# A change to a kernel

A Trainium2 kernel in raw Bass. Each change is traced through the code before it is run; then its result is given, and at the end why.

## The inputs

From the reference program:

~~~python
D_MODEL = 1024
BATCH = 1
SEQ = 512
DEPTH = 2
DEC_BATCH = 8
DEC_SEQ = 4
PAST_LEN = 256
PAGE_SIZE = 128
HEAD_DIM = 64
N_HEADS_A = 6
N_KV_A = 2
N_HEADS_B = 6
N_IDX_HEADS = 4
IDX_DIM = 64
TOPK_MAX = 256
POOL_WINDOWS = (2, 4, 8, 16)
N_POOL_GROUPS = 4
POOL_GROUP_DIM = 64
POOL_STATE = 15
WIDTH_A = N_HEADS_A * HEAD_DIM
WIDTH_KV_A = N_KV_A * HEAD_DIM
WIDTH_B = N_HEADS_B * HEAD_DIM
WIDTH_C = N_POOL_GROUPS * POOL_GROUP_DIM
MIX_WIDTH = WIDTH_A + WIDTH_B + WIDTH_C
IN_SPLITS = (WIDTH_A, WIDTH_KV_A, WIDTH_KV_A, N_IDX_HEADS * IDX_DIM, IDX_DIM, N_IDX_HEADS, WIDTH_B, WIDTH_B, WIDTH_B, WIDTH_C)
IN_WIDTH = sum(IN_SPLITS)
D_FF = 2816
CONV_WIDTH = 3
PLE_DIM = 256
ROPE_THETA = 10000.0
Q_BLOCK = 128
EPS = 1e-6
kernel_name = 'hybrid_dsa_stickbreak_pool_decoder_step'
~~~

The reference program's inputs, by name, type and shape:

~~~text
x_prompt: float32 [1, 512, 1024]
x_sample: float32 [8, 4, 1024]
cache_a_k: float32 [2, 20, 128, 2, 64]
cache_a_v: float32 [2, 20, 128, 2, 64]
cache_idx_k: float32 [2, 20, 128, 64]
cache_b_k: float32 [2, 20, 128, 6, 64]
cache_b_v: float32 [2, 20, 128, 6, 64]
state_pool: float32 [2, 8, 15, 256]
state_conv: float32 [2, 8, 2, 2816]
page_table: int32 [8, 2]
p_prompt: float32 [2, 1, 512, 256]
p_sample: float32 [2, 8, 4, 256]
g_attn: float32 [2, 1024]
w_in: float32 [2, 1024, 2372]
g_q_a: float32 [2, 64]
g_k_a: float32 [2, 64]
w_pool: float32 [2, 4, 64, 64]
pool_scale: float32 [2, 256]
w_out: float32 [2, 1024, 1024]
g_ffn: float32 [2, 1024]
w_up: float32 [2, 1024, 5632]
conv_w: float32 [2, 3, 2816]
conv_b: float32 [2, 2816]
w_down: float32 [2, 2816, 1024]
g_ple: float32 [2, 1024]
w_ple_gate: float32 [2, 1024, 1024]
w_ple_proj: float32 [2, 256, 1024]
~~~

## The kernel

This version passes the check below. Parts that the changes do not touch are left out, as marked.

~~~python
from contextlib import ExitStack
import concourse.bass as bass
import numpy as np
from concourse import mybir
F32 = mybir.dt.float32
F32R = mybir.dt.float32r
BF16 = mybir.dt.bfloat16
I32 = mybir.dt.int32
ALU = mybir.AluOpType
ACT = mybir.ActivationFunctionType
AX = mybir.AxisListType
P = 128
D = 1024
KD = D // P
LAYERS = 2
TP = 512
NB = 8
NS = 4
TS = NB * NS
T = TP + TS
# ... lines 21 to 23 left out
NPAGES = NB * PAST // PAGE
NPOOL = NPAGES * 5 // 4
HD = 64
DFF = 2816
KF = DFF // P
# ... lines 29 to 35 left out
U_IN, U_F, U_OUT, U_UP, U_DOWN, U_PROJ, U_GATE = 0, 12, 20, 28, 72, 96, 98
UNITS = 106
RAW, SPLIT = 4, 2
# ... lines 39 to 57 left out
F_QA, F_KA, F_QI, F_KI, F_QB, F_KB = 0, 3, 4, 6, 7, 10
# ... lines 59 to 68 left out
        for half in range(2):
# ... lines 70 to 106 left out
def build(nc, t_in, t_out):
    ctx = ExitStack()
    with ctx:
# ... lines 110 to 116 left out
        con_bf = sb("con_bf", [P, 4, P], BF16)
# ... lines 118 to 126 left out
        aH = sb("aH", [P, KD, T], F32R, whole)
        aL = sb("aL", [P, KD, T], F32R, whole)
        att = ExitStack()
        featT = sb("featT", [P, 13, T], F32, att)
# ... lines 131 to 135 left out
        relu_s = sb("relu_s", [P, 2, TP], F32, part)
# ... lines 137 to 189 left out
        o_s = sb("o_s", [P, 2, 512], F32, late_dec)
        late_dec.close()
        KT = sb("KT", [P, 8, 512], F32, dec)
# ... lines 193 to 220 left out
        st_tok = sb("st_tok", [2 * NB, DFF], F32, act_low)
# ... lines 222 to 229 left out
        stT = sb("stT", [P, KF, 2 * NB], F32, ffn)
# ... lines 231 to 237 left out
        ps = ctx.enter_context(nc.psum_tensor("ps", [P, 8, 512], F32))
# ... lines 239 to 249 left out
        w_hi, w_lo, w_used = sg("w_hi", UNITS), sg("w_lo", UNITS), sg("w_used", UNITS)
# ... lines 251 to 255 left out
        p_mm, p_ev = sg("p_mm", 12), sg("p_ev", 15)
# ... lines 257 to 259 left out
        t_mm, t_ev = sg("t_mm", 10), sg("t_ev", 10)
        f_ev, bk_tr, bk_ev = sg("f_ev", 6), sg("bk_tr", 5), sg("bk_ev", 5)
# ... lines 262 to 267 left out
        b_z, b_ln, b_max = sg("b_z", 6), sg("b_ln", 6), sg("b_max", 6)
        b_tri, b_exp, b_o, b_cp, b_hi, b_lo = sg("b_tri", 6), sg("b_exp", 6), sg("b_o", 6), sg("b_cp", 2), sg("b_hi", 3), sg("b_lo", 3)
        i_mm, i_relu, i_sc, i_diag, sel_ok = sg("i_mm", 12), sg("i_relu", 12), sg("i_sc", 12), sg("i_diag", 3), sg("sel_ok", 3)
        q_mm, q_max, q_exp, q_norm = sg("q_mm", 12), sg("q_max", 12), sg("q_exp", 24), sg("q_norm", 24)
        pt_mm, pt_ev, o_mm, o_hi, o_lo = sg("pt_mm", 24), sg("pt_ev", 24), sg("o_mm", 4), sg("o_hi", 4), sg("o_lo", 4)
# ... lines 273 to 277 left out
        kt_mm, kt_ev, kq_mm = sg("kt_mm", NPAGES), sg("kt_ev", NPAGES), sg("kq_mm", 4)
# ... lines 279 to 281 left out
        d_zs, d_zt, d_o, d_oc, d_ot = sg("d_zs", 2), sg("d_zt", 1), sg("d_o", 2), sg("d_oc", 2), sg("d_ot", 1)
        d_hi, d_lo = sg("d_hi", 4), sg("d_lo", 4)
        st_ld, st_tr, st_ev, g_zero = sg("st_ld", 16), sg("st_tr", 1), sg("st_ev", 1), sg("g_zero", 1)
# ... lines 285 to 292 left out
        ident = con[:, C_ID:C_ID + P]
        ntri, nones, mean = con[:, C_NTRI:C_NTRI + P], con[:, C_NONE:C_NONE + P], con[:, C_ONE:C_ONE + P]
        eps, one = con[:, C_EPS:C_EPS + 1], con[:, C_1:C_1 + 1]
        id_bf, bb_bf, ba_bf = con_bf[:, 0, :], con_bf[:, 1, :], con_bf[:, 2, :]
        def hold(eng):
            eng.sem_inc(held, 1)
        DOWN_BANK = [0, 4, 6, 4]
        SUM_BANK = [6, 6, 2]
        PP_BANK, PROJ_BANK = [2, 3, 1], [0, 4, 6]
# ... lines 302 to 308 stand in the diff
            return ap2.rearrange("p (h n) -> p h n", h=2)
        def psh(b):
# ... lines 311 to 315 left out
        def normed(i):
            return (aH, aL) if i % 3 == 0 else (bH, bL)
# ... lines 318 to 336 left out
        def bz(h, i, c0=0, n=None):
            b, o = divmod(BOFF[i], 512)
            n = BN[i] - c0 if n is None else n
            return ps[:, 3 * (h % 2) + b, o + c0:o + c0 + n]
# ... lines 341 to 349 left out
        def k_page(pg):
            if pg == 0:
                return dcon[:, 0:512]
            if pg == 1:
                return r_all[:, 0:512]
            if pg < 8:
                return featT[:, F_QB + pg - 2, 0:TP]
            return KPe[:, pg - 8, :] if pg < 13 else KPa[:, pg - 13, :]
# ... lines 358 to 360 left out
        def v_page(pg):
            if pg < 4:
                return VP[:, pg, :]
            return V[:, pg - 4, :] if pg < 8 else k_page(pg - 8)
        def decode_outputs(of):
            got = []
# ... lines 367 to 377 stand in the diff
        def _(sp):
            sp.dma_start(con[:], t_in["con"]).then_inc(con_ld, 16)
# ... lines 380 to 384 left out
            for l in range(LAYERS):
# ... lines 386 to 390 left out
                sp.dma_start(raw[V_CW:V_CW + 3 * KF, :], t_in["conv_w"][L, :, :].rearrange("o j (k p) -> (o j k) p", p=P)).then_inc(vec_ld, 16)
            for l in range(LAYERS):
                L = bass.ds(l, 1)
                def at(s, n):
                    return l * per_layer[s.name] + n
                def load_unit(u, i=0, per_turn=0):
                    sp.wait_ge(w_lo, at(w_lo, u + i * per_turn + 1))
# ... lines 398 to 433 left out
                    for to, of in src:
                        sp.dma_start(to, of).then_inc(w_ld[slot], 16)
# ... lines 436 to 445 left out
                sp.dma_start(pst_tok[0:NB * 15, :], t_in["state_pool"][L].rearrange("o b r c -> (o b r) c")).then_inc(lay_ld, 16)
# ... lines 447 to 533 left out
        def _(pool):
            for l in range(LAYERS):
                L = bass.ds(l, 1)
                steps = Steps(l, POOL_STEPS)
                def at(s, n):
                    return l * per_layer[s.name] + n
# ... lines 540 to 549 left out
                def add_square(i, k):
                    of = squares(i)[:, :]
# ... lines 552 to 672 left out
                with pool.Fori(0, KF // 2) as i:
                    for slot in range(2):
# ... lines 675 to 678 left out
                        pool.tensor_copy(g_s[:, :, 0:2], stT[:, bass.ds(f, 1), :].rearrange("p o (b s) -> p (o b) s", s=2)).then_inc(g_pre, 1)
# ... lines 680 to 687 left out
                        pool.tensor_tensor(Cr[:, slot, TP:T].rearrange("p (b s) -> p b s", s=NS),
                                           Cv[:, slot, TP:].rearrange("p (b s) -> p b s", s=6)[:, :, 2:6],
                                           r_all[:, TP:T].rearrange("p (b s) -> p b s", s=NS), ALU.mult).then_inc(s_r, 1)
                pool.wait_ge(v_mul, at(v_mul, KF + 2))
# ... lines 692 to 695 left out
                if l + 1 < LAYERS:
                    pool.wait_ge(w_used, at(w_used, SPLIT + U_PROJ))
# ... lines 698 to 712 left out
        def _(act):
            for l in range(LAYERS):
                steps = Steps(l, ACT_STEPS)
                def at(s, n):
                    return l * per_layer[s.name] + n
                def copy(out, in_, scale=1.0):
                    return act.activation(out, in_, ACT.Copy, scale=scale)
                def split(u, i=0, per_turn=0):
                    n = u + i * per_turn
                    slot = raw_slot(l, u)
                    act.wait_ge(w_ld[slot], (per_turn // RAW * 16) * i + ld_value(l, u))
                    act.wait_ge(w_used, at(w_used, n + 1))
# ... lines 725 to 728 left out
                def norm_block(i, k):
                    act.wait_ge(h_new, at(h_new, 8 * i + k + 1))
                    copy(normed(i)[0][:, k, :], hT[:, k, :], gain(i, l, k)).then_inc(a_hi, 1)
# ... lines 732 to 750 left out
                if l == 0:
                    act.wait_ge(vec_tr, 1)
                    for q in range(LAYERS):
                        ins = copy(vecT[q][:, :], ps[:, 2 + q, 0:NV])
# ... lines 755 to 760 left out
                def relu(t, e0, e1):
                    for e in range(e0, e1):
                        n = 4 * (t - 1) + e
# ... lines 764 to 770 stand in the diff
                    f0, nb = CH_BLOCKS[c]
                    act.wait_ge(t_mm, at(t_mm, g + 1))
                    copy(featT[:, f0:f0 + nb, P * t:P * t + n],
                         ps[:, 7, 0:nb * P].rearrange("p (b q) -> p b q", q=P)[:, :, 0:n]).then_inc(t_ev, 1)
                def leave(c, t):
# ... lines 776 to 778 left out
                    else:
                        act.wait_ge(w_used, at(w_used, 4 * c + 3 + SPLIT + 1))
# ... lines 781 to 791 left out
                    ins.then_inc(p_ev, 1)
# ... lines 793 to 834 left out
                def stick_exp(h):
                    act.wait_ge(b_z, at(b_z, h + 1))
# ... lines 837 to 841 left out
                def stick_weights(h):
# ... lines 843 to 845 left out
                    act.activation(Ab[:, h % 2, :], bz_all(h), ACT.Exp).then_inc(b_exp, 1)
                def out_copy(q):
                    act.wait_ge(b_o, at(b_o, 2 * q + 2))
                    copy(o_raw[:, q, :], ps[:, 5, :]).then_inc(b_cp, 1)
                def keys_back(t):
                    act.wait_ge(bk_tr, at(bk_tr, t + 1))
                    copy(kb_tok[0:TOKW[t], t, :], ps[0:TOKW[t], 6 + t % 2, 0:384]).then_inc(bk_ev, 1)
                for q in range(3):
# ... lines 854 to 867 left out
                    else:
                        for p in range(2):
                            copy(aH[:, 3 + p, 0:TP], o_raw[:, p, :]).then_inc(b_hi, 1)
# ... lines 871 to 876 left out
                copy(aH[:, 5, 0:TP], ps[:, 5, :]).then_inc(b_hi, 1)
# ... lines 878 to 889 left out
                def a_turned(u):
                    t, j = u // 3, u % 3
                    for n in range(2):
# ... lines 893 to 896 left out
                        copy(probT[:, 0:t + 1, n, j, :], ps[:, TURN_BANK[m % 3], 0:P * (t + 1)].rearrange("p (b q) -> p b q", q=P)).then_inc(pt_ev, 1)
                def a_hi_out(t):
                    act.wait_ge(o_mm, at(o_mm, t + 1))
                    copy(aH[:, 0:3, P * t:P * t + P], ps[:, 4, 0:384].rearrange("p (j q) -> p j q", q=P)).then_inc(o_hi, 1)
# ... lines 901 to 907 left out
                for q in range(2):
                    act.wait_ge(ik_mm, at(ik_mm, q + 1))
                    copy(KTi[:, 4 * q:4 * q + 4, :], ps[:, q, :].rearrange("p (b n) -> p b n", n=P)).then_inc(ik_ev, 1)
                a_turned(11)
                act.wait_ge(ik_sc, at(ik_sc, 1))
                act.activation(rel_d[:, 0:P], ps[:, 6, 0:P], ACT.Relu, scale=0.125)
                act.activation(rel_d[:, P:KEYS_S], ps[:, 7, 0:KEYS_S - P], ACT.Relu, scale=0.125).then_inc(d_relu, 1)
                a_hi_out(3)
                for m in range(2):
                    act.wait_ge(y_mm, at(y_mm, m + 1))
                    act.activation(halves(aH[:, 6 + m, :]), psh(2 * m), ACT.Copy, scale=vec(l, V_PS + m)).then_inc(y_hi, 1)
                for q in range(NPAGES):
# ... lines 920 to 926 stand in the diff
                act.wait_ge(d_zt, at(d_zt, 1))
                act.activation(L_d[:, :], ps[:, 4, 0:384], ACT.Exp).then_inc(act_step, steps.step())
# ... lines 929 to 937 left out
                act.activation(A_d[:, 0:384], ps[:, 4, 0:384], ACT.Exp)
                act.activation(A_n[:, 0:192], ps[0:TS, 5, 0:192], ACT.Exp).then_inc(d_A, 1)
# ... lines 940 to 953 stand in the diff
                root(1)
                def ffn(slot, f, k, uo, i=0, per_turn=0):
# ... lines 956 to 965 left out
                    copy(act_at(actH, f), a_tmp[:, slot, :]).then_inc(f_hi, 1)
# ... lines 967 to 986 left out
                for q in range(2):
                    for mm in range(4):
# ... lines 989 to 991 left out
                        else:
                            act.wait_ge(w_used, at(w_used, U_PROJ + q + SPLIT + 1))
                        copy(halves(projT[:, m, :]), psh(PROJ_BANK[m % 3])).then_inc(pr_ev, 1)
# ... lines 995 to 1008 left out
        def _(dve):
            dve.sem_inc(w_lo, RAW)
# ... lines 1011 to 1025 left out
            dve.tensor_copy(con_bf[:, 2, :], mask[:, P:2 * P]).then_inc(con_cast, 1)
            for l in range(LAYERS):
                steps = Steps(l, DVE_STEPS)
                def at(s, n):
                    return l * per_layer[s.name] + n
                def split(u, i=0, per_turn=0):
# ... lines 1032 to 1035 left out
                    ins.then_inc(w_lo, 1)
# ... lines 1037 to 1062 left out
                def rotate(t, heads, parts):
# ... lines 1064 to 1074 left out
                    dve.tensor_tensor(b[:, :, 32:64], x[:, :, 0:32], sn[:, :, 32:64].to_broadcast([n, heads, 32]), ALU.mult).then_inc(dve_step, steps.step())
# ... lines 1076 to 1087 left out
                def index(t):
                    n = TOKW[t]
                    dve.wait_ge(p_ev, at(p_ev, 5 + t + 1))
                    dve.wait_ge(t_mm, at(t_mm, t + 1))
                    dve.tensor_scalar(wi[0:n, t, :], x_tok[0:n, t, 320:324], 0.5, None, ALU.mult)
                    rotate(t, 5, [(r_tok[0:n, t, 0:320], 0, 320, False), (r_tok[0:n, t, 320:384], 256, 320, False)])
                def weigh(t, e0, e1):
                    W = P * (t + 1)
                    sc = score_of(t)
                    for e in range(e0, e1):
                        n = 4 * (t - 1) + e
                        dve.wait_ge(i_relu, at(i_relu, n + 1))
                        if e == 0:
                            ins = dve.tensor_scalar(sc, relu_s[:, n % 2, 0:W], wi[:, t, 0:1], None, ALU.mult)
                        else:
                            dve.wait_ge(i_sc, at(i_sc, n))
                            ins = dve.scalar_tensor_tensor(sc, relu_s[:, n % 2, 0:W], wi[:, t, e:e + 1], sc, ALU.mult, ALU.add)
                        ins.then_inc(i_sc, 1)
                def select(t, r0, r1):
                    sc = score_of(t)
                    if r0 == r1:
                        return
                    if r0 == 0:
                        dve.wait_ge(i_diag, at(i_diag, t))
                    hold(dve)
                    for _ in range(r0, r1):
                        dve.max(m8[:, :], sc).then_inc(dve_step, steps.step())
                        dve.wait_ge(dve_step, steps.value())
                        hold(dve)
                        dve.match_replace(sc, m8[:, :], sc, TAKEN).then_inc(dve_step, steps.step())
                        dve.wait_ge(dve_step, steps.value())
                        hold(dve)
                    if r1 == ROUNDS:
                        dve.tensor_scalar(bias_of(t), sc, CUT, NEG, ALU.is_gt, ALU.mult).then_inc(sel_ok, 1)
                def feature_out(n):
                    dve.wait_ge(w_used, at(w_used, U_F + n + SPLIT + 1))
                    b = F_BANK[n]
                    if n < 6:
                        blk = (F_QB if n % 2 == 0 else F_KB) + n // 2
                        dve.scalar_tensor_tensor(halves(featT[:, blk, :]), psh(b), 0.125 if n % 2 == 0 else 1.0,
                                                 halves(r_all[:, :]), ALU.mult, ALU.mult).then_inc(f_ev, 1)
# ... lines 1129 to 1134 left out
                    dve.tensor_tensor(u_s[:, m, :, 15:19], ps[:, b + 1, TP - HALF:HALF].rearrange("p (b s) -> p b s", s=NS),
                                      r_all[:, TP:T].rearrange("p (b s) -> p b s", s=NS), ALU.mult).then_inc(u_ev, 1)
# ... lines 1137 to 1155 left out
                index(0)
                split(10)
                index(1)
                split(11)
                index(2)
                index(3)
# ... lines 1162 to 1181 stand in the diff
                    dve.scalar_tensor_tensor(Lb[:, h % 2, :], Lb[:, h % 2, :], 44.0, bz_all(h), ALU.min, ALU.max).then_inc(b_max, 1)
# ... lines 1183 to 1207 stand in the diff
                split(21)
                dve.wait_ge(u_ev, at(u_ev, 2))
                dve.wait_ge(ph_ev, at(ph_ev, 1))
                for m in range(2):
                    ins = dve.tensor_copy(u_c[:, m, :].rearrange("p (b r) -> p b r", r=15), u_s[:, m, :, NS:])
                ins.then_inc(u_cp, 1)
# ... lines 1214 to 1220 stand in the diff
                    if u >= 2:
                        dve.wait_ge(q_exp, at(q_exp, 2 * u - 2))
                    dve.tensor_reduce(stat[:, s, 0, :], ps[:, SOFT_BANK[s]:SOFT_BANK[s] + 2, 0:P * (t + 1)], AX.X, ALU.max).then_inc(dve_step, steps.step())
# ... lines 1224 to 1235 left out
                def a_low(t):
                    cols = slice(P * t, P * t + P)
                    dve.wait_ge(o_hi, at(o_hi, t + 1))
                    lo(aL[:, 0:3, cols], ps[:, 4, 0:384].rearrange("p (j q) -> p j q", q=P), aH[:, 0:3, cols]).then_inc(o_lo, 1)
# ... lines 1240 to 1251 left out
                lo(aL[:, 5, 0:TP], ps[:, 5, :], aH[:, 5, 0:TP]).then_inc(b_lo, 1)
                dve.wait_ge(uo_tr, at(uo_tr, 1))
                dve.tensor_copy(u_tok[0:NB * 15, 0:256], ps[0:NB * 15, 7, 0:256])
                dve.tensor_copy(u_tok[0:15, 256:512], ps[0:15, 7, 256:512]).then_inc(uo_ev, 1)
                row_max(0)
                row_max(1)
                for u in range(12):
# ... lines 1259 to 1267 stand in the diff
                dve.memset(sco_d[:, KEYS_S:], PADDED)
                dve.wait_ge(d_relu, at(d_relu, 1))
                dve.tensor_scalar(rel_d[:, :], rel_d[:, :], wic[:, 0:1], None, ALU.mult).then_inc(d_rel, 1)
                a_low(3)
                for m in range(2):
                    dve.wait_ge(y_hi, at(y_hi, m + 1))
                    dve.scalar_tensor_tensor(halves(aL[:, 6 + m, :]), psh(2 * m), vec(l, V_PS + m), halves(aH[:, 6 + m, :]).bitcast(F32),
# ... lines 1275 to 1310 left out
                for n, ((out, of), (hi, _)) in enumerate(zip(decode_outputs(aL), decode_outputs(aH))):
                    dve.wait_ge(d_hi, at(d_hi, n + 1))
                    lo(out, of, hi).then_inc(d_lo, 1)
                for m in range(KD):
                    split(U_OUT + m + 2)
                    dve.wait_ge(w_used, at(w_used, U_OUT + m + SPLIT + 1))
# ... lines 1317 to 1321 left out
                def ffn(slot, f, uo, i):
# ... lines 1323 to 1325 left out
                    dve.wait_ge(w_used, at(w_used, 2 * f + U_UP + SPLIT + 1))
# ... lines 1327 to 1329 left out
                    dve.tensor_tensor(g_s[:, :, 2:6], ps[:, b + 1, TP - HALF:HALF].rearrange("p (b s) -> p b s", s=NS),
                                      r_all[:, TP:T].rearrange("p (b s) -> p b s", s=NS), ALU.mult).then_inc(g_ev, 1)
# ... lines 1332 to 1344 left out
                    dve.wait_ge(w_used, at(w_used, 2 * f + U_UP + 1 + SPLIT + 1))
# ... lines 1346 to 1380 left out
                for m in range(KD):
                    if m + 2 < KD or l + 1 < LAYERS:
                        split(U_GATE + m + 2)
                    dve.wait_ge(w_used, at(w_used, U_GATE + m + SPLIT + 1))
# ... lines 1385 to 1401 left out
        def _(pe):
            pe.sem_inc(w_used, SPLIT)
# ... lines 1404 to 1414 left out
            for l in range(LAYERS):
                def at(s, n):
                    return l * per_layer[s.name] + n
# ... lines 1418 to 1421 left out
                def dense(bank, u, blocks, xH, xL, first, last, c0=0, stride=P, norm_=None):
                    H, Lo = w_H[u % SPLIT], w_L[u % SPLIT]
                    for n, k in enumerate(blocks):
                        if norm_ is not None:
                            pe.wait_ge(a_lo, at(a_lo, 8 * norm_ + k + 1))
                        w = slice(c0 + stride * n, c0 + stride * n + P)
                        for half in range(2):
                            x = slice(HALF * half, HALF * half + HALF)
                            mm = tri_product(ps[:, bank + half, 0:HALF], H[:, w], Lo[:, w], xH[:, k, x], xL[:, k, x],
                                             first and n == 0, last and n == len(blocks) - 1)
                    return mm
                def square_sum(i):
                    of, last = squares(i), a_tmp[:, 1, :]
# ... lines 1435 to 1454 left out
                def turn(c, t):
                    g, n = 5 * c + t, TOKW[t]
                    pe.wait_ge(rope_ok, at(rope_ok, g + 1))
                    if g >= 1:
                        pe.wait_ge(t_ev, at(t_ev, g))
                    else:
                        pe.wait_ge(ph_ev, at(ph_ev, 1))
                    hold(pe)
                    for b in range(CH_BLOCKS[c][1]):
# ... lines 1464 to 1476 stand in the diff
                        u = 4 * c + k // 2
                        pe.wait_ge(w_lo, at(w_lo, RAW + u + 1))
# ... lines 1479 to 1482 left out
                        for t in range(TILES):
                            i, n = 5 * c + t, TOKW[t]
                            if k == 0:
                                if i >= 7:
                                    pe.wait_ge(p_ev, at(p_ev, i - 6))
# ... lines 1488 to 1495 left out
                        if k % 2:
                            mm.then_inc(w_used, 1)
# ... lines 1498 to 1510 left out
                def feature(n, half, k0=0, k1=KD):
# ... lines 1512 to 1514 left out
                    if k0 == 0 and half == 0:
                        pe.wait_ge(w_lo, at(w_lo, RAW + u + 1))
                    if k0 == 0:
                        if n == 0:
                            pe.wait_ge(p_ev, at(p_ev, 9 + half))
                        elif n == 1:
                            pe.wait_ge(p_ev, at(p_ev, 11 + half))
                        elif n == 2:
                            pe.wait_ge(p_ev, at(p_ev, 13 + half))
                        elif n < 7:
                            pe.wait_ge(f_ev, at(f_ev, n))
                        else:
                            pe.wait_ge(u_ev, at(u_ev, 1))
                        if n == 3 and half:
                            pe.wait_ge(i_relu, at(i_relu, 12))
                    for k in range(k0, k1):
                        wk = slice(P * k, P * k + P)
                        mm = tri_product(ps[:, F_BANK[n] + half, 0:HALF], H[:, wk], Lo[:, wk], aH[:, k, x], aL[:, k, x], k == 0, k == KD - 1)
                    if half and k1 == KD:
                        mm.then_inc(w_used, 1)
# ... lines 1535 to 1558 stand in the diff
                        mm = pe.matmul(bz(h, i), ntri, b_blk(Lb, h, i), start=False, stop=i == 3, skip_group_check=True)
                        for j in range(i + 1, 4):
                            pe.matmul(bz(h, i, P * (j - i)), nones, b_blk(Lb, h, j), start=False, stop=j == 3, skip_group_check=True)
                    mm.then_inc(b_tri, 1)
                def b_out(q):
                    pe.wait_ge(b_exp, at(b_exp, 2 * q + 2))
                    for i in range(4):
                        for h in (2 * q, 2 * q + 1):
                            mm = pe.matmul(ps[HD * (h % 2):HD * (h % 2) + HD, 5, P * i:TP], V[:, i, P + HD * h:P + HD * h + HD],
                                           b_blk(Ab, h, i), start=i == 0, stop=i == 3, skip_group_check=True)
                            if i == 3:
                                mm.then_inc(b_o, 1)
                def keys_turn(t):
                    if t >= 2:
                        pe.wait_ge(bk_ev, at(bk_ev, t - 1))
                    else:
                        pe.wait_ge(u_ev, at(u_ev, 2))
                    for j in range(3):
# ... lines 1577 to 1584 stand in the diff
                    if q < 2:
                        remainders(2 * q + 1)
                        feature(2 * q + 4, 0)
# ... lines 1588 to 1602 left out
                def a_logits(u):
# ... lines 1604 to 1607 left out
                    elif u == 0:
                        pe.wait_ge(b_exp, at(b_exp, 6))
# ... lines 1610 to 1630 left out
                def a_out(t):
                    pe.wait_ge(pt_ev, at(pt_ev, 6 * t + 6))
                    if t >= 1:
                        pe.wait_ge(o_lo, at(o_lo, t))
# ... lines 1635 to 1670 left out
                for m in range(2):
                    pe.wait_ge(pooled_ok, at(pooled_ok, m + 1))
                    hold(pe)
                    for half in range(2):
                        for g in range(2):
                            rows = slice(HD * g, HD * g + HD)
                            mm = pe.matmul(ps[rows, 2 * m + half, 0:HALF], w_pool[rows, m, :], pooled[rows, m, HALF * half:HALF * half + HALF],
# ... lines 1678 to 1680 left out
                pe.matmul(ps[0:TS, 6, 0:KEYS_S], con[:, C_SUM:C_SUM + TS], rel_d[:, :], start=True, stop=True).then_inc(d_sum, 1)
                def page_turn(q):
# ... lines 1683 to 1693 stand in the diff
                        for c in range(4):
                            rows = slice(TS * c, TS * c + TS)
                            if j == 0:
                                mm = pe.matmul(ps[rows, g, cols], qam[:, 4 * g + c, :], keys(c, 0), start=first, stop=True, skip_group_check=True)
                            else:
                                mm = pe.matmul(ps[rows, 2 + g, cols], qbm[:, j - 1, 4 * g + c, :], keys(c, j), start=first and j == 1, stop=True,
                                               skip_group_check=True)
                    return mm
                def page_logits(grp):
# ... lines 1703 to 1709 stand in the diff
                pe.wait_ge(y_lo, at(y_lo, 2))
                for grp in range(4):
# ... lines 1712 to 1715 left out
                for g in range(2):
                    quarter_products(g, slice(PAST, KEYS_S), lambda c, j: featT[:, F_KB + j - 1 if j else F_KA, TP:T], False)
                for g in range(2):
                    mm = pe.matmul(ps[:, 2 + g, PAST:KEYS_S], id_bf, new_bf[:, TS * g:TS * g + TS], start=False, stop=True, skip_group_check=True)
                mm.then_inc(d_new, 1)
                g_ = dict(start=False, stop=True, skip_group_check=True)
                own = ident.rearrange("p (c r) -> p c r", r=TS)
                heads = own[:, :, 0:24]
                def packed(ap):
                    return ap.rearrange("p (c r) -> p c r", c=4)
                for g in range(2):
                    pe.wait_ge(d_zs, at(d_zs, g + 1))
                    if g == 0:
                        pe.wait_ge(kt_ev, at(kt_ev, NPAGES))
                    for p in range(2):
                        pe.matmul(packed(ps[:, 4, 192 * p + 96 * g:192 * p + 96 * g + 96]), zb_s[:, g, P * p:P * p + P], heads,
# ... lines 1732 to 1746 stand in the diff
                pe.matmul(z1, ntri, L1, **g_)
                pe.matmul(z1, nones[0:TS, :], L_n[:, :], **g_)
                pe.matmul(z0, ntri, L0, **g_)
                pe.matmul(z0, nones, L1, **g_)
                pe.matmul(z0, nones[0:TS, :], L_n[:, :], **g_)
                pe.matmul(zn, ntri[0:TS, 0:TS], L_n[:, :], **g_).then_inc(d_tri, 1)
                pe.wait_ge(d_nrm, at(d_nrm, 2))
                for g in range(2):
                    for p in range(2):
                        pe.transpose(ps[:, 6, P * (2 * g + p):P * (2 * g + p) + P], P_d[:, g, P * p:P * p + P], ident)
                    mm = pe.transpose(ps[0:TS, 0, P * g:P * g + P], P_d[:, g, PAST:KEYS_S], ident)
# ... lines 1758 to 1760 left out
                for g in range(2):
                    for p in range(3):
                        if p < 2:
                            pe.wait_ge(vp_ld[2 * g + p], at(vp_ld[2 * g + p], 4 * 32))
# ... lines 1765 to 1793 stand in the diff
                        pe.wait_ge(w_lo, at(w_lo, RAW + U_UP + n + 1))
                        if j % 2 == 0 and not first:
# ... lines 1796 to 1800 left out
                        dense(2 * j, j, range(KD), bH, bL, True, True, norm_=1 if first and j == 0 else None).then_inc(w_used, 1)
# ... lines 1802 to 1806 left out
                pe.wait_ge(v_mul, at(v_mul, KF - 2 + 3))
                hold(pe)
                for m in range(KD):
                    for q in range(3):
                        u = U_DOWN + 3 * m + q
                        pe.wait_ge(w_lo, at(w_lo, RAW + u + 1))
# ... lines 1813 to 1817 left out
                        dense(DOWN_BANK[m % 4], u, range(8 * q, 8 * q + DOWN_K[q]), actH, actL, q == 0, q == 2).then_inc(w_used, 1)
                    if m == 5:
                        pe.wait_ge(p_ld, at(p_ld, 32))
                        pe.wait_ge(v_mul, at(v_mul, KF + 2))
# ... lines 1822 to 1828 left out
                pe.wait_ge(g_keep, at(g_keep, KF))
# ... lines 1830 to 1834 left out
                for q in range(2):
                    u = U_PROJ + q
                    pe.wait_ge(w_lo, at(w_lo, RAW + u + 1))
                    for mm_ in range(4):
# ... lines 1839 to 1846 left out
                        mm.then_inc((w_used if mm_ == 3 else pr_mm), 1)
                    if q == 0:
                        square_sum(2)
                for m in range(KD):
                    u = U_GATE + m
                    pe.wait_ge(w_lo, at(w_lo, RAW + u + 1))
# ... lines 1853 to 1859 left out
                    dense(2 * (m % 3), u, range(KD), bH, bL, True, True, norm_=2 if m == 0 else None).then_inc(w_used, 1)
# ... lines 1861 to 1880 left out
    for kind, lead, rows in (("p", (LAYERS, 1), TP), ("s", (LAYERS, NB), NS)):
# ... lines 1882 to 1900 left out
~~~

## The check

Each version is built for the chip and then run in the instruction-level simulator with its race detector on. The run must end, and the outputs must be finite and agree with the reference within bounds. A version can fail by a data race, a semaphore race, a deadlock, NaN or inf, wrong values, a read of memory that it has not written, or a refusal by the build. The simulator fills memory that was never written with NaN and refuses most reads of bytes that still belong to an earlier tile. The race detector takes semaphore waits and drains, with what follows from them, as order. Queue order serves between TensorE's matmuls and transposes, except in the row-tile case below; on another engine it does not order a compute instruction's write after an earlier compute instruction's read, whatever the distance. It also counts as data races, when nothing orders them, two engines on one PSUM bank and 32-partition quadrant, reads included; two matmuls from different row tiles of one tiling mode into one bank and quadrant; and two Pool instructions in which different Q7 cores both read or both write the same 16 partitions, the cores being counted from each operand's start partition. A wait on an engine's compute instruction covers its earlier compute instructions. Most reads of SBUF or PSUM bytes last written under another tensor's name are refused, padding included.

## Change 1, to the kernel above

~~~diff
--- before.py
+++ after.py
@@ -302,7 +302,9 @@
         KEEP_BANK = [6, 7, 6, 7, 6, 7]
         SOFT_BANK = [0, 6]
         TURN_BANK = [2, 3, 5]
+        PAGE_BANK = [5, 7, 4]
         F_BANK = [1, 3, 5, 6, 6, 6, 6, 6]
+        I_BANK = [7, 0]
         def act_at(of, f):
             return of[:, bass.ds(f, 1), :].rearrange("p o n -> p (o n)")
         def halves(ap2):
@@ -367,11 +369,11 @@
             for i in range(2):
                 rows = slice(HD * i, HD * i + HD)
                 got.append((of[rows, 3:6, TP:T].rearrange("p j (b s) -> p j b s", s=NS),
-                            ps[rows, 1, 0:192].rearrange("p (j b i s) -> p j b i s", b=NB, i=2, s=NS)[:, :, :, i, :]))
+                            ps[rows, 6, 0:192].rearrange("p (j b i s) -> p j b i s", b=NB, i=2, s=NS)[:, :, :, i, :]))
             for n in range(2):
                 rows = slice(HD * n, HD * n + HD)
                 got.append((of[rows, 0:3, TP:T].rearrange("p j (b s) -> p j b s", s=NS),
-                            ps[rows, 5, 0:192].rearrange("p (b n j s) -> p j b n s", n=2, j=3, s=NS)[:, :, :, n, :]))
+                            ps[rows, 6, 192:384].rearrange("p (b n j s) -> p j b n s", n=2, j=3, s=NS)[:, :, :, n, :]))
             return got
         block = ctx.enter_context(nc.Block())
         @block.sync
@@ -764,7 +766,7 @@
                         act.wait_ge(i_mm, at(i_mm, n + 1))
                         if n >= 2:
                             act.wait_ge(i_sc, at(i_sc, n - 1))
-                        act.activation(relu_s[:, n % 2, 0:P * (t + 1)], ps[:, 7, 0:P * (t + 1)], ACT.Relu,
+                        act.activation(relu_s[:, n % 2, 0:P * (t + 1)], ps[:, I_BANK[e % 2], 0:P * (t + 1)], ACT.Relu,
                                        scale=0.125).then_inc(i_relu, 1)
                 def turned(c, t):
                     g, n = 5 * c + t, TOKW[t]
@@ -920,7 +922,7 @@
                     act.wait_ge(kt_mm, at(kt_mm, q + 1))
                     if q >= 8:
                         act.wait_ge(kq_mm, at(kq_mm, (q - 8) // 4 + 1))
-                    copy(KT[:, q % 8, :], ps[:, 5 - q % 2, :]).then_inc(kt_ev, 1)
+                    copy(KT[:, q % 8, :], ps[:, PAGE_BANK[q % 3], :]).then_inc(kt_ev, 1)
                 act.wait_ge(d_new, at(d_new, 1))
                 for g in range(2):
                     copy(zb_s[:, g, :], ps[:, 2 + g, 0:KEYS_S]).then_inc(d_zs, 1)
@@ -940,14 +942,14 @@
                 act.wait_ge(d_ptm, at(d_ptm, 1))
                 copy(PT_d[:, :, :], ps[:, 6, :].rearrange("p (a q) -> p a q", q=P))
                 copy(PT_n[:, :, :], ps[0:TS, 0, 0:2 * P].rearrange("p (a q) -> p a q", q=P)).then_inc(d_pte, 1)
-                act.wait_ge(st_tr, at(st_tr, 1))
-                copy(stT[:, :, :], ps[:, 7, 0:KF * 2 * NB].rearrange("p (f b) -> p f b", b=2 * NB)).then_inc(st_ev, 1)
                 for g in range(2):
                     act.wait_ge(d_o, at(d_o, g + 1))
-                    copy(o_s[:, g, :], ps[:, 2 + g, :]).then_inc(d_oc, 1)
+                    copy(o_s[:, g, :], ps[:, 4 + g, :]).then_inc(d_oc, 1)
                 act.wait_ge(d_ot, at(d_ot, 1))
                 for out, of in decode_outputs(aH):
                     copy(out, of).then_inc(d_hi, 1)
+                act.wait_ge(st_tr, at(st_tr, 1))
+                copy(stT[:, :, :], ps[:, 7, 0:KF * 2 * NB].rearrange("p (f b) -> p f b", b=2 * NB)).then_inc(st_ev, 1)
                 for m in range(KD):
                     split(U_OUT + m + 2)
                     norm_block(1, m)
@@ -1162,20 +1164,21 @@
                 split(12)
                 index(4)
                 split(13)
-                weigh(1, 0, 3)
+                weigh(1, 0, 2)
                 feature_out(0)
-                weigh(1, 3, 4)
+                weigh(1, 2, 4)
                 split(14)
-                weigh(2, 0, 3)
+                select(1, 0, 2)
+                weigh(2, 0, 2)
+                select(1, 2, 3)
+                weigh(2, 2, 4)
                 feature_out(1)
-                weigh(2, 3, 4)
                 split(15)
-                select(1, 0, 1)
-                weigh(3, 0, 1)
-                select(1, 1, 2)
-                weigh(3, 1, 3)
+                select(1, 3, 5)
+                weigh(3, 0, 2)
+                select(1, 5, 6)
+                weigh(3, 2, 4)
                 feature_out(2)
-                weigh(3, 3, 4)
                 split(16)
                 def stick_max(h):
                     dve.wait_ge(b_ln, at(b_ln, h + 1))
@@ -1183,25 +1186,25 @@
                 def stick_lo(q):
                     dve.wait_ge(b_hi, at(b_hi, q + 1))
                     lo(aL[:, 3 + q, 0:TP], ps[:, 6, :], aH[:, 3 + q, 0:TP]).then_inc(b_lo, 1)
-                select(1, 2, 7)
+                select(1, 6, 11)
                 stick_max(0)
                 stick_max(1)
                 feature_out(3)
                 split(17)
-                select(1, 7, 16)
-                select(2, 0, 4)
+                select(1, 11, 16)
+                select(2, 0, 7)
                 feature_out(4)
                 split(18)
-                select(2, 4, 7)
+                select(2, 7, 10)
                 stick_max(2)
                 stick_max(3)
                 feature_out(5)
                 split(19)
-                select(2, 7, 16)
-                select(3, 0, 2)
+                select(2, 10, 16)
+                select(3, 0, 4)
                 feature_out(6)
                 split(20)
-                select(3, 2, 5)
+                select(3, 4, 7)
                 stick_max(4)
                 stick_max(5)
                 feature_out(7)
@@ -1214,7 +1217,7 @@
                 for p in range(2):
                     dve.wait_ge(b_hi, at(b_hi, p + 1))
                     lo(aL[:, 3 + p, 0:TP], o_raw[:, p, :], aH[:, 3 + p, 0:TP]).then_inc(b_lo, 1)
-                select(3, 5, 11)
+                select(3, 7, 13)
                 def row_max(u):
                     t, s = u // 3, u % 2
                     dve.wait_ge(q_mm, at(q_mm, u + 1))
@@ -1259,9 +1262,9 @@
                     a_norm(u)
                     if u + 2 < 12:
                         row_max(u + 2)
-                    if u < 5:
-                        select(3, 11 + u, 12 + u)
-                    elif u == 6:
+                    if u < 3:
+                        select(3, 13 + u, 14 + u)
+                    elif u == 4:
                         decode_queries()
                     if u >= 5 and (u - 2) % 3 == 0:
                         a_low((u - 2) // 3 - 1)
@@ -1464,13 +1467,18 @@
                         mm = pe.transpose(ps[:, 7, P * b:P * b + n], r_tok[0:n, t, P * b:P * b + P], ident[0:n, 0:n])
                     mm.then_inc(t_mm, 1)
                 def index(t, e):
-                    if (t, e) == (1, 0):
-                        pe.wait_ge(t_ev, at(t_ev, 10))
-                    else:
-                        pe.wait_ge(i_relu, at(i_relu, 4 * (t - 1) + e))
-                    rows = slice(HD * (e % 2), HD * (e % 2) + HD)
-                    pe.matmul(ps[:, 7, 0:P * (t + 1)], featT[rows, F_QI + e // 2, P * t:P * t + P], featT[rows, F_KI, 0:P * (t + 1)],
-                              start=True, stop=True).then_inc(i_mm, 1)
+                    n = 4 * (t - 1) + e
+                    for i in range(2):
+                        if n + i == 0:
+                            pe.wait_ge(t_ev, at(t_ev, 10))
+                        elif n + i == 1:
+                            pe.wait_ge(p_ev, at(p_ev, 15))
+                        else:
+                            pe.wait_ge(i_relu, at(i_relu, n + i - 1))
+                    for i in range(2):
+                        rows = slice(HD * i, HD * i + HD)
+                        pe.matmul(ps[:, I_BANK[i], 0:P * (t + 1)], featT[rows, F_QI + e // 2, P * t:P * t + P], featT[rows, F_KI, 0:P * (t + 1)],
+                                  start=True, stop=True).then_inc(i_mm, 1)
                 for c in range(3):
                     w = CHUNK[c][1] - CHUNK[c][0]
                     for k in range(KD):
@@ -1535,24 +1543,30 @@
                 for t in range(1, 4):
                     for half in range(2):
                         feature(t - 1, half, 0, 4)
-                        index(t, 2 * half)
+                        if t > 1:
+                            index(t, 2 * half)
+                        elif half:
+                            index(1, 0)
                         feature(t - 1, half, 4, KD)
-                        index(t, 2 * half + 1)
-                def logits(h):
-                    rows = slice(HD * (h % 2), HD * (h % 2) + HD)
-                    pe.wait_ge(f_ev, at(f_ev, (2, 3, 4, 4, 6, 6)[h]))
-                    if h == 0:
+                    if t == 1:
+                        index(1, 2)
+                def logits(q):
+                    pe.wait_ge(f_ev, at(f_ev, 2 * q + 2 if q else 3))
+                    if q == 0:
                         pe.wait_ge(p_ev, at(p_ev, 15))
-                    elif h >= 2:
-                        pe.wait_ge(b_exp, at(b_exp, h - 1))
-                    if h >= 3 and h % 2:
-                        pe.wait_ge(b_cp, at(b_cp, h // 2))
+                        pe.wait_ge(i_relu, at(i_relu, 12))
+                    else:
+                        pe.wait_ge(b_exp, at(b_exp, 2 * q))
+                        pe.wait_ge(b_cp, at(b_cp, q))
                     for i in range(4):
-                        pe.matmul(bz(h, i), featT[rows, F_KB + h // 2, P * i:P * i + P], featT[rows, F_QB + h // 2, P * i:TP],
-                                  start=i != 3, stop=False, skip_group_check=True)
-                    for i in range(4):
-                        mm = pe.matmul(bz(h, i, 0, P), id_bf, bb_bf, start=False, stop=True, skip_group_check=True)
-                    mm.then_inc(b_z, 1)
+                        for n in range(2):
+                            rows = slice(HD * n, HD * n + HD)
+                            pe.matmul(bz(n, i), featT[rows, F_KB + q, P * i:P * i + P], featT[rows, F_QB + q, P * i:TP],
+                                      start=i != 3, stop=False, skip_group_check=True)
+                    for n in range(2):
+                        for i in range(4):
+                            mm = pe.matmul(bz(n, i, 0, P), id_bf, bb_bf, start=False, stop=True, skip_group_check=True)
+                        mm.then_inc(b_z, 1)
                 def remainders(h):
                     pe.wait_ge(b_max, at(b_max, h + 1))
                     for i in range(4):
@@ -1577,8 +1591,7 @@
                         mm = pe.transpose(ps[0:TOKW[t], 6 + t % 2, P * j:P * j + P], featT[:, F_KB + j, P * t:P * t + TOKW[t]], ident)
                     mm.then_inc(bk_tr, 1)
                 for q in range(3):
-                    logits(2 * q)
-                    logits(2 * q + 1)
+                    logits(q)
                     feature(2 * q + 3, 0)
                     feature(2 * q + 3, 1)
                     remainders(2 * q)
@@ -1683,11 +1696,14 @@
                     if q % 4 == 0:
                         pe.wait_ge(kp_ld[q // 4], at(kp_ld[q // 4], 4 * 32))
                         hold(pe)
-                    if q >= 2:
-                        pe.wait_ge(kt_ev, at(kt_ev, q - 1))
+                    if q == 2:
+                        pe.wait_ge(o_lo, at(o_lo, 4))
+                        hold(pe)
+                    if q >= 3:
+                        pe.wait_ge(kt_ev, at(kt_ev, q - 2))
                         hold(pe)
                     for b in range(4):
-                        mm = pe.transpose(ps[:, 5 - q % 2, P * b:P * b + P], k_page(q)[:, P * b:P * b + P], ident)
+                        mm = pe.transpose(ps[:, PAGE_BANK[q % 3], P * b:P * b + P], k_page(q)[:, P * b:P * b + P], ident)
                     mm.then_inc(kt_mm, 1)
                 def quarter_products(g, cols, keys, first):
                     for j in range(4):
@@ -1703,7 +1719,6 @@
                     g, p = divmod(grp, 2)
                     pe.wait_ge(kt_ev, at(kt_ev, 4 * grp + 4))
                     quarter_products(g, slice(P * p, P * p + P), lambda c, j: KT[:, (4 * grp + c) % 8, P * j:P * j + P], p == 0).then_inc(kq_mm, 1)
-                pe.wait_ge(o_lo, at(o_lo, 4))
                 for q in range(8):
                     page_turn(q)
                 pe.wait_ge(d_qp, at(d_qp, 1))
@@ -1732,15 +1747,12 @@
                                   start=g == 0 and p == 0, stop=True, skip_group_check=True)
                     mm = pe.matmul(packed(ps[0:TS, 5, 96 * g:96 * g + 96]), zb_s[:, g, PAST:KEYS_S], heads, start=g == 0, stop=True, skip_group_check=True)
                 mm.then_inc(d_zt, 1)
-                pe.wait_ge(st_ld, at(st_ld, 16))
-                hold(pe)
-                for f in range(KF):
-                    mm = pe.transpose(ps[:, 7, 16 * f:16 * f + 16], st_tok[:, P * f:P * f + P], ident[0:16, 0:16])
-                mm.then_inc(st_tr, 1)
                 pe.wait_ge(d_bias, at(d_bias, 1))
                 for g in range(2):
                     mm = pe.matmul(ps[:, g, 0:KEYS_S], rep_bf[:, P * g:P * g + P], bias_d[:, :], **g_)
                 mm.then_inc(d_log, 1)
+                for _ in range(14):
+                    pe.matmul(ps[:, 7, :], id_bf, con_bf[:, :, :].rearrange("p a n -> p (a n)"), start=True, stop=True)
                 pe.wait_ge(d_sp, at(d_sp, 1))
                 L0, L1 = L_d[:, 0:192], L_d[:, 192:384]
                 z0, z1, zn = ps[:, 4, 0:192], ps[:, 4, 192:384], ps[0:TS, 5, 0:192]
@@ -1765,29 +1777,38 @@
                         for c in range(4):
                             a = 96 * g + 24 * c
                             of, v = (A_d[:, 192 * p + a:192 * p + a + TS], v_page(8 * g + 4 * p + c)) if p < 2 else (A_n[:, a:a + TS], V[0:TS, 4, :])
-                            pe.matmul(ps[TS * c:TS * c + TS, 2 + g, 0:384], of, v[:, P:512], start=p == 0, stop=True, skip_group_check=True)
+                            pe.matmul(ps[TS * c:TS * c + TS, 4 + g, 0:384], of, v[:, P:512], start=p == 0, stop=True, skip_group_check=True)
                     if g == 0:
                         pe.wait_ge(d_pte, at(d_pte, 1))
                     for p in range(3):
                         for c in range(4):
                             of, v = (PT_d[:, 2 * g + p, TS * c:TS * c + TS], v_page(8 * g + 4 * p + c)) if p < 2 else (PT_n[:, g, TS * c:TS * c + TS], V[0:TS, 4, :])
-                            mm = pe.matmul(ps[TS * c:TS * c + TS, 2 + g, 384:512], of, v[:, 0:P], **g_)
+                            mm = pe.matmul(ps[TS * c:TS * c + TS, 4 + g, 384:512], of, v[:, 0:P], **g_)
                     mm.then_inc(d_o, 1)
+                pe.wait_ge(st_ld, at(st_ld, 16))
+                hold(pe)
+                for f in range(KF):
+                    mm = pe.transpose(ps[:, 7, 16 * f:16 * f + 16], st_tok[:, P * f:P * f + P], ident[0:16, 0:16])
+                mm.then_inc(st_tr, 1)
                 for g in range(2):
                     pe.wait_ge(d_oc, at(d_oc, g + 1))
                     for j in range(3):
-                        pe.matmul(packed(ps[:, 1, 64 * j + TS * g:64 * j + TS * g + TS]), o_s[:, g, P * j:P * j + P], own[:, :, 8 * j:8 * j + 8],
+                        pe.matmul(packed(ps[:, 6, 64 * j + TS * g:64 * j + TS * g + TS]), o_s[:, g, P * j:P * j + P], own[:, :, 8 * j:8 * j + 8],
                                   start=g == 0 and j == 0, stop=True, skip_group_check=True)
-                    mm = pe.matmul(packed(ps[:, 5, 96 * g:96 * g + 96]), o_s[:, g, 384:512], heads, start=g == 0, stop=True, skip_group_check=True)
+                    mm = pe.matmul(packed(ps[:, 6, 192 + 96 * g:192 + 96 * g + 96]), o_s[:, g, 384:512], heads, start=False, stop=True, skip_group_check=True)
                 mm.then_inc(d_ot, 1)
-                pe.wait_ge(st_ev, at(st_ev, 1))
+                for m in range(2):
+                    pe.wait_ge(w_lo, at(w_lo, RAW + U_OUT + m + 1))
+                    dense(2 * m, U_OUT + m, (6, 7), aH, aL, True, False, c0=6 * P)
                 pe.wait_ge(d_lo, at(d_lo, 4))
                 for m in range(KD):
                     u = U_OUT + m
                     pe.wait_ge(w_lo, at(w_lo, RAW + u + 1))
+                    if m == 3:
+                        pe.wait_ge(st_ev, at(st_ev, 1))
                     if m >= 3:
                         pe.wait_ge(h_new, at(h_new, KD + m - 2))
-                    dense(2 * (m % 3), u, range(KD), aH, aL, True, True).then_inc(w_used, 1)
+                    dense(2 * (m % 3), u, range(6 if m < 2 else KD), aH, aL, m >= 2, True).then_inc(w_used, 1)
                 def up(i, first=False):
                     for j in range(4):
                         n = 4 * i + j
~~~

### Trace

1. Hunks in diff order.
- `PAGE_BANK = [5, 7, 4]` and `I_BANK = [7, 0]` are new.
- `decode_outputs` reads bank 6 columns 0:192 and 192:384, where it read banks 1 and 5.
- ACT `relu` reads `I_BANK[e % 2]`, and the page copies read `PAGE_BANK[q % 3]`.
- `o_s` is copied from banks 4+g, and the `stT` copy moves after the `d_hi` copies.
- DVE regroups `weigh`, `select` and `feature_out`, and `decode_queries` moves from u=6 to u=4.
- PE `index` issues pairs into banks 7 and 0, and `logits(q)` interleaves two heads.
- `page_turn` has three banks, and the wait on `o_lo` moves to q=2.
- PE gains 14 extra matmuls into bank 7. The `st_tr` transposes move later, d_o goes to banks 4+g, and d_ot goes to bank 6.
- Blocks 6 and 7 of U_OUT units 0 and 1 start before `d_lo`. The `st_ev` wait moves to m=3.

2. Index pairs. For t=1, e=0, n=0: the waits are `t_ev` 10 (bank 7) and `p_ev` 15 (bank 0). For e=2, n=2: `i_relu` 1 and 2. For the last pair, t=3, e=2, n=10: `i_relu` 9 and 10. Score n lands in bank `I_BANK[n % 2]`, whose last reader was relu n-2, done at `i_relu` n-1. The count agrees. Row tiles 0:64 and 64:128 go to different banks, and each bank always gets the same row tile, so no row-tile conflict arises.

3. Can the pairs hang? Relu n needs `i_sc` n-1. `index(2, 2)` waits for `i_relu` 6, relu 5 needs `i_sc` 4, and `weigh(1, 2, 4)` supplies it. `index(3, 2)` waits for `i_relu` 10, relu 9 needs `i_sc` 8, and `weigh(2, 2, 4)` supplies that before `feature_out(1)`. Features 0 to 2 wait only on `p_ev`, so the later `feature_out` does not block PE. The ACT order of relu calls and the Pool work before `i_diag` are left out; no printed line makes a cycle.

4. Select rounds. t=1: 0-2, 2-3, 3-5, 5-6, 6-11, 11-16. t=2: 0-7, 7-10, 10-16. t=3: 0-4, 4-7, 7-13, then 13, 14, 15 at u=0, 1, 2. Each totals 16, so `dve_step` counts and `sel_ok` hold. `select(1, 0, 2)` follows `weigh(1, 2, 4)`, and it first waits for `i_diag` 1. The body of `decode_queries` is left out.

5. Logits. Head n uses banks 3n to 3n+2, so the two row tiles use separate banks. Blocks keep the order i=0..3, with `start=i != 3`. q=0 waits for `f_ev` 3 and `i_relu` 12, the latter freeing bank 0. q=1 waits for `b_exp` 2, `b_cp` 1 and `f_ev` 4; q=2 waits for 4, 2 and 6. Feature 5 is issued in q=1, before `logits(2)`. These close.

6. Page turns. q=0 writes bank 5 and q=1 writes bank 7 with no new wait. Who read them? `a_turned` read bank 5 and `act.activation(rel_d[:, P:KEYS_S], ps[:, 7, ...` read bank 7, both at or before `d_relu` on ACT. DVE's `d_rel` follows `d_relu`, and PE's `d_sum` matmul takes `rel_d`; its wait line is left out, but the operand is that one. q=2 uses bank 4 after `o_lo` 4. q=3 needs page 0 out, `kt_ev` 1; q=15 needs `kt_ev` 13. Both match `q - 2`.

7. Extra matmuls. Bank 7's last page is q=13, and PE already waited for `kt_ev` 16. The moving operand is 4×128=512 bf16 columns over all four `con_bf` slices, a legal width. Slices 0 to 2 have names. Is slice 3 written? The lines filling `con_bf` are left out except for slice 2, so this stays an open doubt, not a finding.

8. d_o into banks 4 and 5. Their readers before this are the Exp reads into `A_d` and `A_n`, ended by `d_A`; the matmuls take `A_d` as operand. The column-0:384 matmul with `start=p == 0` clears the bits, and columns 384:512 then overwrite first and add after, as the Trainium skill's PSUM page describes for a bank and quadrant. `o_s` reads the same banks 4+g.

9. d_ot into bank 6. The last reader, `copy(PT_d...`, precedes `d_pte`, on which PE waits. The first matmul (g=0, j=0) starts the bank over all partitions; the other column ranges, 64j+32g and 192+96g up to 384, are disjoint, so `start=False` overwrites them. The values are right.

10. Who reads bank 6 after `d_ot`? The list `got` has four entries: rows 0:64, rows 64:128 (columns 0:192), rows 0:64, rows 64:128 (columns 192:384). All are now bank 6. ACT runs `for out, of in decode_outputs(aH): copy(out, of).then_inc(d_hi, 1)` with no wait inside. DVE runs `dve.wait_ge(d_hi, at(d_hi, n + 1))` then `lo(out, of, hi)`, which takes the same PSUM `of`.

11. By hand: ACT copies entry 0 and raises `d_hi` to 1. DVE starts `lo` on entry 0, reading bank 6, partitions 0:64. ACT meanwhile copies entry 1, partitions 64:128, other quadrants. ACT then copies entry 2, bank 6, partitions 0:64. Does anything order that copy after DVE's entry 0? ACT waits on no `d_lo`, and the only wait before the loop is `d_ot`. Nothing does. Entry 3 on ACT against entry 1 on DVE repeats it in quadrants 2 and 3. Before the change, entries 2 and 3 stood in bank 5 and entries 0 and 1 in bank 1, so these pairs were apart. The PSUM page counts ScalarE against VectorE reads of one bank and quadrant as a collision even at disjoint columns.

12. Remaining places. The early U_OUT products use banks 0 to 3: bank 0 was read by the `PT_n` copy before `d_pte`, banks 2 and 3 by `zb_s` before `d_zs`. Block range (6, 7) with `c0=6 * P` picks the matching weight columns, and the later `range(6)` continues without a start. m=2 uses banks 4 and 5, freed by `d_oc` 2. PE reaches `d_lo` without needing `st_ev`, so ACT's later `stT` copy cannot deadlock.

13. Weighing. The unordered ACT and DVE reads of bank 6 in quadrants 0 to 3 follow from printed lines on every schedule, in both layers. The fourth slice of `con_bf` is only a doubt; `decode_queries` and `i_diag` are unseen. The forecast is a data race reported as a PSUM bank conflict between ACT's copies and DVE's `lo` at the decode outputs.

Verdict before the run: it fails with a data race (chance of passing: 6 in 100).

### Result

The version failed with a data race.

~~~text
PsumBankConflict: PSUM bank conflict (core 0): DVE READ(ps) and the earlier Activation READ(ps) both use PSUM bank 6, partitions 0-31, and nothing orders them: the earlier instruction is Activation instruction #223 and engine DVE is only synchronized with Activation instructions through #221.
Prior Instruction I-3829 : ACT Activation out=[dt.float32r@aH_set+512:[[4352, 64], [544, 3], [1, 32]]] in=[dt.float32@ps_set+3264:[[4096, 64], [4, 3], [24, 8], [1, 4]], 0, 1, 0] func=ActivationFunctionType.Copy  update:S[d_hi]++1
Current Instruction I-5794 : DVE TensorTensor wait:S[d_hi]>=1 out=[dt.float32r@aL_set+2144:[[4352, 64], [544, 3], [1, 32]]] in=[dt.float32@ps_set+3072:[[4096, 64], [8, 24], [1, 4]], dt.float32@aH_set+2144:[[4352, 64], [544, 3], [1, 32]]] op=AluOpType.subtract  update:S[d_lo]++1
~~~

## Trying a fix

Step 11 found it: Activation #223 (I-3829, `ps_set+3264`, bank 6 column 192) is entry 2, while I-5794 (`ps_set+3072`) is DVE's `lo` of entry 0, synchronized only through #221. ACT must wait for `d_lo` 1 before entry 2 and `d_lo` 2 before entry 3.

~~~diff
--- before.py
+++ after.py
@@ -947,5 +947,7 @@
                     copy(o_s[:, g, :], ps[:, 4 + g, :]).then_inc(d_oc, 1)
                 act.wait_ge(d_ot, at(d_ot, 1))
-                for out, of in decode_outputs(aH):
+                for entry, (out, of) in enumerate(decode_outputs(aH)):
+                    if entry >= 2:
+                        act.wait_ge(d_lo, at(d_lo, entry - 1))
                     copy(out, of).then_inc(d_hi, 1)
                 act.wait_ge(st_tr, at(st_tr, 1))
~~~

Entry 2 now follows DVE's entry 0 and entry 3 follows its entry 1; the remaining overlaps lie in different quadrants. DVE's entries 0 and 1 need only `d_hi` 1 and 2, raised before the new waits, so no cycle arises. `d_lo` still gains four per layer. The remaining risk is a hidden fault in left-out lines, such as the fourth slice of `con_bf` or an unseen user of bank 6. Chance of passing: 85 in 100.

The patched version passed the check.

The run confirms the order that the two waits add: each late copy follows the DVE read that shared its quadrants. The patched version was not run on a chip. The patch cures the fault and keeps bank 6; ACT may no longer run more than two entries ahead of DVE there. "ACT must wait" is too strong: separate banks for the two pairs, as before the change, would also part the reads.

## Why change 1 failed

The rule stands in the check and on the PSUM page of the Trainium skill: ScalarE and VectorE may not access one bank and 32-partition quadrant at once, reads included, and disjoint columns do not help. Until the change, banks 1 and 5 kept the two pairs of entries apart, so `d_hi`, which orders DVE after ACT only, was enough.

The PSUM page reports ScalarE-read against VectorE-read collisions measured on trn2, with an error and mostly wrong data. On a chip the decode outputs are at risk when the two reads overlap in time; that timing was not run.

The trace in hindsight. Steps 10 and 11 decided it, and the pair they named is the one reported.

Step 3 is false in "Features 0 to 2 wait only on `p_ev`": each first half also has `pe.wait_ge(w_lo, at(w_lo, RAW + u + 1))`. No hang follows: `split(14)` stands after `weigh(1, 2, 4)`, whose scores PE issues in the t=1 pass.

Step 5 rested on the unprinted `BOFF`, step 6 on the unprinted wait before `d_sum`. Step 8 rested on the unprinted wait for `d_A`, and its list of readers is short: the page copies and the Exp into `L_d` also read banks 4 or 5 earlier on ACT, and `d_A` covers them too. Step 12 named no earlier reader for bank 1.

The patched version keeps the 14 extra matmuls and passes, so step 7's doubt about the fourth `con_bf` slice is settled for the simulator, as are the doubts about `decode_queries` and `i_diag`.

To carry over. When results are packed into one PSUM bank, list every access of that bank by quadrant, reads and TensorE writes included, and find what orders each pair that shares a quadrant on two engines. Disjoint columns do not part such a pair, and a count that orders only one direction leaves later reads on the leading engine free to collide.
